# A change to a kernel

A Trainium2 kernel in raw Bass. Each change is traced through the code before it is run; then its result is given, and at the end why.

## The inputs

From the reference program:

~~~python
D_MODEL = 1024
BATCH = 1
SEQ = 256
DEPTH = 2
DN_HEAD_DIM = 128
DN_HEADS = D_MODEL // (2 * DN_HEAD_DIM)
DN_WIDTH = DN_HEADS * DN_HEAD_DIM
DN_CONV = 5
DN_CHUNK = 64
HG_EXPAND = 128
HG_HEAD_DIM = 128
HG_HEADS = D_MODEL // (2 * HG_HEAD_DIM)
HG_KEY_WIDTH = HG_HEADS * HG_EXPAND
HG_VAL_WIDTH = HG_HEADS * HG_HEAD_DIM
HG_CHUNK = 32
D_FF = 2816
FFN_CONV = 3
EPS = 1e-6
IN_SIZES = (3 * DN_WIDTH, DN_WIDTH, 2 * DN_HEADS, 2 * DN_HEADS,
            HG_KEY_WIDTH, HG_KEY_WIDTH, HG_KEY_WIDTH, HG_VAL_WIDTH, HG_VAL_WIDTH,
            D_MODEL, D_MODEL)
IN_COLS = 4 * DN_WIDTH + 4 * DN_HEADS + 3 * HG_KEY_WIDTH + 2 * HG_VAL_WIDTH + 2 * D_MODEL
HEAD_DIM = 64
N_HEADS = D_MODEL // HEAD_DIM
A_KV_HEADS = 4
CMP_BLOCK = 32
CMP_STRIDE = 16
CMP_HIDDEN = 256
SEL_BLOCK = 64
N_SELECT = 16
WINDOW_A = 512
QUERY_BLOCK = 128
B_KV_HEADS = 2
WINDOW_B = 128
N_A_LAYERS = max(1, DEPTH // 2)
CONV_WIDTH = 3
ROPE_THETA = 10000.0
NEG = -1e30
FORCE = 1e6
def setup_inputs(seed=0):
    out = dict(first_inputs(seed))
    for name, value in second_inputs(seed + 1).items():
        if name != "x":
            out[name + "_2"] = value
    return out
def setup_inputs(seed=0):
    import zlib
    import numpy as np
    out = dict(_drawn_inputs(seed))
    spreads = {}
    factors = {'dn_norm': 4.406,
     'hg_norm': 4.816,
     'ffn_conv_bias': 3.147,
     'norm_attn_2': 6.011,
     'norm_ffn_2': 2.77,
     'kv_norm_2': 8.0,
     'b_sinks_2': 9.368,
     'ffn_conv_b_2': 2.82,
     'final_norm_2': 8.061}
    for name, (base, spread) in spreads.items():
        noise = np.random.default_rng([zlib.crc32(name.encode()), seed]).standard_normal(out[name].shape)
        drawn = base * np.exp(spread * noise) if base else spread * noise
        out[name] = jnp.asarray(drawn.astype(out[name].dtype))
    for name, factor in factors.items():
        out[name] = (out[name] * factor).astype(out[name].dtype)
    return out
~~~

## The kernel

This version passes the check below. Parts that the changes do not touch are left out, as marked.

~~~python
import numpy as np
from contextlib import ExitStack
import concourse.bass as bass
from concourse import mybir
F = mybir.dt.float32
R = mybir.dt.float32r
U8 = mybir.dt.uint8
ALU = mybir.AluOpType
ACT = mybir.ActivationFunctionType
AX = mybir.AxisListType.X
NEG = -1e30
EPS = 1e-6
NRAW = 3
# ... lines 14 to 16 left out
    at, n = {}, 0
# ... lines 18 to 22 left out
        at[name] = n
        n += w
    return at, n
CN = {n: i * 128 for i, n in enumerate(
    ["ident", "TU", "TL", "MF", "MZ", "MB", "MP", "ROT"])}
# ... lines 28 to 37 left out
    def up(self, *key, of=None):
        self.n += self.by
        if key:
            self.value[key] = self.n
        if of is not None:
            of.append((self.h, self.n))
        return self.h, self.by
# ... lines 45 to 47 left out
        key = key if isinstance(key, tuple) else (key,)
# ... lines 49 to 52 left out
        self.bank, self.former, self.emptied = {}, {}, {}
# ... lines 54 to 58 left out
        self.bank[key], self.former[key] = i, former
        return self.tiles[i]
    def give(self, *key):
        self.free.append((self.bank[key], key))
    def before(self, *key):
        return self.emptied.get(self.former[key], [])
    def out(self, *key):
        return self.emptied.setdefault(key, []) if self.dry else []
# ... lines 67 to 71 left out
    def wait_ge(self, h, v):
        if v > self.seen.get(id(h), 0):
            self.seen[id(h)] = v
            self.e.wait_ge(h, v)
# ... lines 76 to 78 left out
def v3(x, n):
    return x.rearrange("p (a b) -> p a b", a=n)
def program(nc, a):
    P_AT, P_W = par_layout()
    ctx = ExitStack()
    with ctx:
        def sb(name, w, dt=F):
            return ctx.enter_context(nc.sbuf_tensor(name, [128, w], dt))
        def line(name, by=1):
            lines.append(Line(ctx.enter_context(nc.semaphore(name)), by))
# ... lines 89 to 91 left out
        RAW = sb("RAW", NRAW * 2048)
        XH, XL = sb("XH", 2048, R), sb("XL", 2048, R)
        X = sb("X", 2048)
        C = sb("C", CN_W)
# ... lines 96 to 98 left out
        id16, mb16, mp16 = (M16[:, 128 * j:128 * j + 128] for j in range(3))
        SM = sb("SM", 512)
        ONES = sb("ONES", 128)
        with nc.sbuf_tensor("SB", [128, 13312], F) as SB:
# ... lines 103 to 106 left out
        with nc.sbuf_tensor("SA", [128, 11280], F) as SA:
            pass
        INH, INL = sb("INH", 22 * 256, R), sb("INL", 22 * 256, R)
        ps = Banks([ctx.enter_context(nc.psum_tensor(f"PS{i}", [128, 512], F)) for i in range(8)])
        P, A, V = line("s_pe_group_done"), line("s_act_done"), line("s_dve_done")
        s_x = [line(f"s_x_loaded{i}", 16) for i in range(4)]
        s_par, s_cn, s_mk = line("s_par_loaded", 16), line("s_cn_loaded", 16), line("s_mk_loaded", 16)
        s_raw = [line(f"s_raw_loaded{i}", 16) for i in range(NRAW)]
        s_mv = line("s_mv_loaded", 16)
        s_w2, s_cd, s_out = line("s_w2_loaded", 16), line("s_cd_loaded", 16), line("s_out_stored", 16)
        def par(name, i=0, n=1):
            return PR[:, P_AT[name] + i:P_AT[name] + i + n]
        def cn(name, w=128):
            return C[:, CN[name]:CN[name] + w]
        def fence(*key):
            return P[key], A[key], V[key]
        ident, ones = cn("ident"), ONES[:, :]
# ... lines 124 to 131 left out
        NORM = {"m0": ("mix_norm", 0), "m1": ("mix_norm", 8), "f0": ("ffn_norm", 0), "f1": ("ffn_norm", 8),
                "g0": ("norm_ffn_2", 0), "g1": ("norm_ffn_2", 8), "sk": ("kv_norm_2", 0), "s": ("norm_attn_2", 8)}
        def norm_gain(st, k):
            if st == "n":
                return WFN[:, k:k + 1]
            name, at = NORM[st]
# ... lines 138 to 141 left out
        plan, as_is = [], set()
# ... lines 143 to 171 left out
        for c in range(4):
            plan.append((a["b_w_q"][c], 2048))
        for c in range(4):
            plan.append((a["b_w_out"][c], 2048))
# ... lines 176 to 184 stand in the diff
        def slot_before(i):
            return split[nth[i] - NWS] if nth[i] >= NWS else None
        q_, k_, vt = SA[:, 0:1024], SA[:, 1024:2048], SA[:, 2048:3072]
        it, hq = SA[:, 3072:4096], SA[:, 4096:5120]
        bb = SA[:, 5120:5120 + 8 * 258].rearrange("p (c t) -> p c t", c=8)
        kk_ = SA[:, 7184:9232]
        vf = SA[:, 9232:10256]
# ... lines 192 to 198 stand in the diff
        rq = att
        CV = [SB[:, 0:512], SB[:, 512:1024]]
        AR = [SB[:, 1024:1536], SB[:, 1536:2048]]
# ... lines 202 to 230 stand in the diff
            B = 2 << lv
            hf = B // 2
            for b0 in range(0, 128, B):
                lo, hi = slice(b0, b0 + hf), slice(b0 + hf, b0 + B)
                for rows, cols in ([(hi, lo)] if kind == 0 else [(lo, hi)] if kind == 1 else [(lo, hi), (hi, lo)]):
                    yield out[rows, :, cols], src[rows, :, cols]
        def level_mask(kind, lv):
            return MKv[:, kind, lv].unsqueeze(1).to_broadcast([128, 4, 128])
# ... lines 239 to 286 left out
        def tensor(e):
            w = Waits(e)
            use = iter(range(len(plan)))
            def mm(out, l, r, start, stop):
                return e.matmul(out, l, r, start=start, stop=stop, skip_group_check=True)
            def tr(out, x, k=128):
                return e.transpose(out, x, ident[0:k, 0:k])
            def bank(*key):
                p = ps.take(*key)
                for s in ps.before(*key):
                    w.wait_ge(*s)
                return p
            def chunk():
                i = next(use)
                w.wait_ge(*A["w hi", i])
                w.wait_ge(*V["w lo", i])
                return i, half(WH, i), half(WL, i)
# ... lines 304 to 306 left out
            def feat(key, nk=8, st=None, width=256, xh=XH, xl=XL, xo=0, ready=x_halves, opens=None):
                i, wh, wl = chunk()
                for g in range(0, width // 128, 2):
                    p = bank(*key, g // 2)
                    for k in range(nk):
                        if k == 6 and opens is not None:
                            square_sum(opens)
                        x = slice((xo + k) * 256, (xo + k) * 256 + 256)
                        ready(st, xo + k)
                        for j in range(2):
                            s = slice(k * width + (g + j) * 128, k * width + (g + j) * 128 + 128)
                            o = p[:, j * 256:j * 256 + 256]
                            mm(o, wh[:, s], xh[:, x], k == 0 and j == 0, False)
                            mm(o, wh[:, s], xl[:, x], False, False)
                            last = mm(o, wl[:, s], xh[:, x], False, k == nk - 1)
                    last.then_inc(*P.up("ps", *key, g // 2))
                P.note("w", i)
# ... lines 324 to 383 left out
            def mixer(l):
# ... lines 385 to 429 left out
                for h in range(4):
                    if h < 3:
                        ps.give(st, "f", h + 1, 0)
                    pg, pq = bank(st, "kk", h), bank(st, "kq", h)
                    w.wait_ge(*V["k", st, h // 2])
# ... lines 435 to 442 stand in the diff
                        p = bank(st, "row", h, d)
# ... lines 444 to 452 stand in the diff
                        feat((st, "f", h + 2), st=st)
# ... lines 454 to 459 left out
                def side_placed(g4, lv, side):
                    w.wait_ge(*V["placed", st, g4, lv, side])
                    w.wait_ge(*A["placed", st, g4, lv, side])
                def dn_y(g4, lv):
                    p = bank(st, "y", g4, lv)
# ... lines 465 to 471 stand in the diff
                    w.wait_ge(*A["y", st, g4, lv])
# ... lines 473 to 482 left out
                def hg_mm(n):
# ... lines 484 to 489 left out
                    for s in range(2):
# ... lines 491 to 494 left out
                        last.then_inc(*P.up("ps", st, "hg", n, s))
                        ps.give(st, "hg", n, s)
                def hg_diag():
# ... lines 498 to 501 left out
                    for s in range(2):
                        p = bank(st, "hgd", s)
                        for h in range(4):
# ... lines 505 to 510 stand in the diff
                        dn_y(g4, lv)
# ... lines 512 to 519 left out
                    n += 2
# ... lines 521 to 530 stand in the diff
                    w.wait_ge(*A["att", st])
# ... lines 532 to 535 left out
                    last.then_inc(*P.up("ps", st, "ohg", p_))
                    ps.give(st, "ohg", p_)
                def w_solve(d, j, rhs):
# ... lines 539 to 542 left out
                    last.then_inc(*P.up("ps", st, "ws", d, j))
# ... lines 544 to 549 left out
                for d in range(2):
# ... lines 551 to 587 stand in the diff
                    w.wait_ge(*V["y lo", st, k // 2])
# ... lines 589 to 596 left out
            def down(st, nxt):
                banks = [bank(st, "down", n) for n in range(4)]
                P.note("sq", nxt)
                for c in range(11):
# ... lines 601 to 603 left out
                    for kk, f in order:
                        k = 2 * c + kk
                        xs, ws = slice(k * 256, k * 256 + 256), slice(kk * 1024 + f * 128, kk * 1024 + f * 128 + 128)
# ... lines 607 to 634 left out
            def rope_q(st, c):
                w.wait_ge(*A["q raw", st, c])
                for i in (2 * c, 2 * c + 1):
                    rope_tile((st, "rope q", i), RAWQ[:, i * 256:i * 256 + 256], None, cn("ROT"))
            def nsa():
                st = "n"
                def cmp_in(n, raw_, copied):
                    w.wait_ge(*copied)
                    w.wait_ge(*s_cd["n"])
                    for g in range(4):
                        p = bank(st, "cx", n, g)
                        mm(p[:, 0:256], (d0, d1)[g % 2], raw_[:, (g // 2) * 256:(g // 2) * 256 + 256], True, True) \
                            .then_inc(*P.up("ps", st, "cx", n, g))
# ... lines 648 to 654 stand in the diff
                        last = mm(p[0:60, 0:256], cxv[n][:, 8 * hf + q, :], raw(i)[:, q * 256:q * 256 + 256],
# ... lines 656 to 893 left out
        def scalar(e):
            w = Waits(e)
            at = {"use": 0, "split": 0}
            def act(out, x, f, *key, bias=0.0, scale=1.0, of=None):
                e.activation(out, x, f, bias=bias, scale=scale).then_inc(*A.up(*key, of=of))
            def cp(out, x, *key, of=None):
                e.copy(out, x).then_inc(*A.up(*key, of=of))
            def tables(name):
                e.preload_act_table_set(name)
            def waits(*pairs):
                for s in pairs:
                    w.wait_ge(*s)
            def split_to(c):
                while at["split"] <= min(c, len(plan) - 1):
                    i = at["split"]
# ... lines 909 to 915 stand in the diff
            def chunk():
                at["use"] += 1
                split_to(at["use"] + NWS - 1)
# ... lines 919 to 921 left out
            def rms(st):
                waits(P["ps", "sq", st], V["eps"], V["nw", st])
                act(rs, ps["sq", st][:, 0:256], ACT.Ln, "ln", st, bias=eps, scale=1.0 / 1024, of=ps.out("sq", st))
                w.wait_ge(*A["ln", st])
# ... lines 926 to 939 left out
            def mixer(l):
# ... lines 941 to 950 left out
                for c in range(6):
# ... lines 952 to 963 left out
                    if c == 4 and l == 0:
                        w.wait_ge(*s_cn["cn"])
                chunk()
                finish(5)
                for c in range(2):
# ... lines 969 to 971 left out
                    act(hq[:, s], hq[:, s], ACT.Silu, "hq", st, c)
# ... lines 973 to 983 stand in the diff
                act(gw1, gw1, ACT.Ln, "g ln", st, bias=1.0)
                act(nea, par("a_log", l * 8, 8), ACT.Exp, "nea", st)
# ... lines 986 to 1009 left out
                for j in range(2):
                    w.wait_ge(*P["ps", st, "vt", j])
# ... lines 1012 to 1020 stand in the diff
# ... lines 1021 to 1027 left out
                A.note("f2", st)
# ... lines 1029 to 1034 stand in the diff
                def dn_y(g4, lv):
# ... lines 1036 to 1076 left out
                for lv in range(1, 7):
# ... lines 1078 to 1090 left out
                    if lv > 2:
# ... lines 1092 to 1140 stand in the diff
                    chunk()
                    for n in range(2):
                        s = slice((4 * c + 2 * n) * 256, (4 * c + 2 * n) * 256 + 512)
                        waits(V["merged", st, c, n], P["gates", st])
# ... lines 1145 to 1148 left out
            def down(st, nxt):
# ... lines 1150 to 1153 left out
                for n in range(4):
# ... lines 1155 to 1159 left out
                    if nxt == "n":
                        waits(*fence("sq", nxt))
                        for k in (0, 1):
                            s = slice((2 * n + k) * 256, (2 * n + k) * 256 + 256)
                            act(SQ2[n][:, k * 256:k * 256 + 256], X[:, s], ACT.Square, "sq2", n,
                                scale=par("final_norm", 2 * n + k))
# ... lines 1166 to 1171 left out
            def ffn1(l):
# ... lines 1173 to 1179 left out
                for c in range(11):
# ... lines 1181 to 1185 left out
                    for h in range(2):
                        s = slice(h * 256, h * 256 + 256)
                        f = 2 * c + h
                        act(b[:, s], x[:, s], ACT.Identity, "tap", st, c,
                            bias=par("ffn_conv_bias", l * 22 + f), scale=par("ffn_conv", l * 66 + 22 + f))
# ... lines 1191 to 1391 left out
        def vector(e):
            w = Waits(e)
            at = {"use": 0, "split": 0}
            def tt(out, x, y, op, *key, of=None):
                e.tensor_tensor(out, x, y, op).then_inc(*V.up(*key, of=of))
            def ts(out, x, s1, s2, op0, op1, *key, of=None):
                if op1 is None:
                    e.tensor_scalar(out, x, s1, None, op0).then_inc(*V.up(*key, of=of))
                else:
                    e.tensor_scalar(out, x, s1, s2, op0, op1).then_inc(*V.up(*key, of=of))
            def stt(out, x, s, y, op0, op1, *key, of=None):
                e.scalar_tensor_tensor(out=out, in0=x, scalar=s, in1=y, op0=op0, op1=op1).then_inc(*V.up(*key, of=of))
            def cp(out, x, *key, of=None):
                e.tensor_copy(out, x).then_inc(*V.up(*key, of=of))
            def waits(*pairs):
                for s in pairs:
                    w.wait_ge(*s)
            def low(out, x, hi, *key, of=None):
                tt(out, x, hi.bitcast(F), ALU.subtract, *key, of=of)
# ... lines 1411 to 1418 left out
            def chunk(n=1):
                for _ in range(n):
                    at["use"] += 1
                    split_to(at["use"] + NWS - 2)
# ... lines 1423 to 1452 left out
            def scaled(out, bank, *key):
                w.wait_ge(*P["ps", *bank])
                tt(v3(out, 2), v3(ps[bank][:, :], 2), rs2, ALU.mult, *key, of=ps.out(*bank))
            def turn_rs(st, by):
                w.wait_ge(*P["ps", st, "rsT"])
                ts(rsT, ps[st, "rsT"][:, 0:32].rearrange("p (j n) -> p j n", j=2)[:, :, 0], by, None, ALU.mult, None, "rsT", st,
# ... lines 1459 to 1465 stand in the diff
                for j in range(2):
                    tt(ex[:, 8 * j:8 * j + 8], lb[:, 8 * j:8 * j + 8], m, ALU.subtract, "lb in")
                w.wait_ge(*A["lb exp"])
                tt(s, ex[:, 0:8], ex[:, 8:16], ALU.add, "lb sum")
                w.wait_ge(*V["lb sum"])
                e.reciprocal(s, s).then_inc(*V.up("lb rec"))
                w.wait_ge(*V["lb rec"])
                for j in range(2):
                    tt(ex[:, 8 * j:8 * j + 8], ex[:, 8 * j:8 * j + 8], s, ALU.mult, "lb soft")
                w.wait_ge(*V["lb soft"])
# ... lines 1476 to 1488 left out
            def mixer(l):
# ... lines 1490 to 1492 left out
                def conv(c):
# ... lines 1494 to 1496 left out
                    for n, o in enumerate((-2, 1, 2)):
                        lo, hi = max(0, -o), min(256, 256 - o)
# ... lines 1499 to 1522 left out
                if l == 0:
# ... lines 1524 to 1538 stand in the diff
                tt(gw1, gw1, gw2, ALU.min, "g min", st)
                w.wait_ge(*A["g ln", st])
                stt(gw2, gw2, 0.0, gw1, ALU.max, ALU.add, "g sp", st)
# ... lines 1542 to 1551 stand in the diff
                e.memset(bb[:, :, 0:1], 0.0).then_inc(*V.up("bb0", st))
# ... lines 1553 to 1582 left out
                for h in range(4):
                    if h < 3:
                        forget(h + 1)
# ... lines 1586 to 1614 stand in the diff
                V.note("at", st)
# ... lines 1616 to 1618 left out
                def cpred(out, m, data, *key, of=None):
                    e.copy_predicated(out, m, data).then_inc(*V.up(*key, of=of))
                def blocks_turned(out, x, *key):
                    e.transpose(out, x).then_inc(*V.up(*key))
                def dn_first(g4):
# ... lines 1624 to 1630 stand in the diff
                    d = g4 // 2
                    x = slice(g4 * 512, g4 * 512 + 512)
                    for side, M in ((0, XIv), (1, XTv)):
                        kind = d if side == 0 else 1 - d
                        if side == 1 and lv < 5:
                            w.wait_ge(*V["placed", st, g4, lv, 0])
# ... lines 1637 to 1643 left out
                def hg_exp(n):
# ... lines 1645 to 1647 left out
                    B = 2 << lv
# ... lines 1649 to 1661 left out
                def hg_mul(n):
# ... lines 1663 to 1671 left out
                    B = 2 << lv
# ... lines 1673 to 1676 left out
                def hg_mm(n):
# ... lines 1678 to 1682 left out
                    for s in range(2):
                        waits(P["ps", st, "hg", n, s], A["diag", st])
# ... lines 1685 to 1693 left out
                tt(ZR[2], kk_[:, 0:1024], kk_[:, 1024:2048], ALU.add, "k sum", st)
# ... lines 1695 to 1703 stand in the diff
                    dn_z(2, lv)
                    dn_z(3, lv)
                    n += 2
# ... lines 1707 to 1751 stand in the diff
                        sm = slice(2048 + s.start, 2048 + s.stop)
                        low(INL[:, sm], MG[n], INH[:, sm], "mg lo", st, c, n)
# ... lines 1754 to 1774 left out
            def conv(out, x, t, o, taps, *key):
                w.wait_ge(*A["tap", *key])
                tt(v3(out, 2)[:, :, 1:256], v3(out, 2)[:, :, 1:256], v3(t, 2)[:, :, 0:255], ALU.add, "conv 1", *key)
                lo, hi = max(0, -o), min(256, 256 - o)
# ... lines 1779 to 2124 left out
            scale_x("fin2", "final_norm_2", rs, dst)
# ... lines 2126 to 2138 stand in the diff
            load(0)
            e.dma_start(C[:, :], a["cn"]).then_inc(*s_cn.up("cn"))
# ... lines 2141 to 2157 left out
        ps.dry = False
# ... lines 2159 to 2174 left out
def constants():
# ... lines 2176 to 2178 left out
    cn = np.zeros((128, CN_W), f)
# ... lines 2180 to 2205 left out
    for lv in range(7):
# ... lines 2207 to 2225 left out
    cp = i["a_cmp_pos_2"][0]
# ... lines 2227 to 2232 left out
        pe(cp[0]), pe(cp[1])], axis=1))
# ... lines 2234 to 2271 left out
~~~

## The check

Each version is built for the chip and then run in the instruction-level simulator with its race detector on. The run must end, and the outputs must be finite and agree with the reference within bounds. A version can fail by a data race, a semaphore race, a deadlock, NaN or inf, wrong values, a read of memory that it has not written, or a refusal by the build. The simulator fills memory that was never written with NaN and refuses most reads of bytes that still belong to an earlier tile. The race detector takes semaphore waits and drains, with what follows from them, as order. Queue order serves between TensorE's matmuls and transposes, except in the row-tile case below; on another engine it does not order a compute instruction's write after an earlier compute instruction's read, whatever the distance. It also counts as data races, when nothing orders them, two engines on one PSUM bank and 32-partition quadrant, reads included; two matmuls from different row tiles of one tiling mode into one bank and quadrant; and two Pool instructions in which different Q7 cores both read or both write the same 16 partitions, the cores being counted from each operand's start partition. A wait on an engine's compute instruction covers its earlier compute instructions. Most reads of SBUF or PSUM bytes last written under another tensor's name are refused, padding included.

## Change 1, to the kernel above

~~~diff
--- before.py
+++ after.py
@@ -176,9 +176,17 @@
         ffn_plan(a["f2_in1"], a["f2_out1"])
         split = [i for i in range(len(plan)) if i not in as_is]
         nth = {i: n for n, i in enumerate(split)}
+        MIXERS = (0, 68)
         CD_LOADS = {141: "n", 193: "s"}
+        slot, slot_former, last_in = [], [], [None] * NRAW
+        for i in range(len(plan)):
+            mixing = [b for b in MIXERS if b + 18 <= i < b + 30]
+            s = min(range(NRAW - 1 if mixing else NRAW), key=lambda n: -1 if last_in[n] is None else last_in[n])
+            slot.append(s)
+            slot_former.append(last_in[s])
+            last_in[s] = i
         def raw(i):
-            return RAW[:, (i % NRAW) * 2048:(i % NRAW) * 2048 + plan[i][1]]
+            return RAW[:, slot[i] * 2048:slot[i] * 2048 + plan[i][1]]
         def half(W, i):
             s = (nth[i] % NWS) * 2048
             return W[:, s:s + plan[i][1]]
@@ -192,7 +200,8 @@
         qkv = [SA[:, 0:512], SA[:, 512:1024], SA[:, 1024:1536], SA[:, 1536:2048],
                SA[:, 9232:9744], SA[:, 9744:10256]]
         ZR = [SA[:, 9232:10256], SA[:, 10256:11280], SA[:, 0:1024]]
-        ATd, ATc, QKT = SB[:, 0:2048], SB[:, 2048:3072], SB[:, 3072:6144]
+        AT6 = SB[:, 0:3072].rearrange("p (b h n) -> p b h n", b=6, h=4)
+        QKT = SB[:, 3072:6144]
         XI, XT = SB[:, 6144:8192], SB[:, 8192:10240]
         YBs = [SB[:, 10240:10752], SB[:, 10752:11264], SA[:, 1024:1536], SA[:, 1536:2048]]
         att = SB[:, 11264:13312]
@@ -202,29 +211,32 @@
         TP = [SB[:, 2048:2560], SB[:, 2560:3072]]
         abT = SB[0:16, 2048:2304]
         sg = SM[:, 40:256]
-        beta, nbeta, g_, gc = (v3(sg[:, 16 * j:16 * j + 16], 2) for j in range(4))
-        gw1, gw2, nea = v3(sg[:, 64:80], 2), v3(sg[:, 80:96], 2), sg[:, 96:104]
+        lb_, bg, g_, gc = (v3(sg[:, 16 * j:16 * j + 16], 2) for j in range(4))
+        gw1, gw2, nea = v3(sg[:, 64:96], 2), v3(sg[:, 96:128], 2), sg[:, 128:136]
         gB = XT.rearrange("p (j c n) -> p j c n", j=2, c=8)
         HT = [[SB[:, 6144 + 512 * m:6656 + 512 * m] for m in range(3)],
               [SB[:, 7680:8192], SB[:, 10240:10752], SB[:, 10752:11264]]]
         Dm = [att[:, 384 * n:384 * n + 384] for n in range(4)]
-        ATdv = ATd.rearrange("p (d j h n) -> p d j h n", d=2, j=2, h=4)
-        ATcv = ATc.rearrange("p (d h n) -> p d h n", d=2, h=4)
         QKv = QKT.rearrange("p (d h n) -> p d h n", d=2, h=4)
         MKv = MK[:, :].rearrange("p (k l n) -> p k l n", k=3, l=7)
         XIv, XTv = (x.rearrange("p (g h n) -> p g h n", g=4, h=4) for x in (XI, XT))
-        ATg = ATd.rearrange("p (g h n) -> p g h n", g=4, h=4)
         YBv = [y.rearrange("p (h n) -> p h n", h=4) for y in YBs]
         attv = att.rearrange("p (h s t) -> p h s t", h=4, s=2)
         HGI = [(kind, lv) for lv in (7, 0, 1, 2, 3, 4, 5, 6) for kind in range(2)]
-        Wv = ATdv
         TM = [YBv[0], YBv[1]]
         vtv = vt.rearrange("p (j h n) -> p j h n", j=2, h=4)
         itv = it.rearrange("p (j h n) -> p j h n", j=2, h=4)
         O, rr, sqo = XI, XT, att
-        zg = SA[:, 7680:9728]
-        gt = [SB[:, 0:2048], SB[:, 2048:4096]]
+        zg = RAW[:, 2048 * (NRAW - 1):2048 * NRAW]
+        gt = [SA[:, o:o + 512] for o in (4096, 4608, 5120, 9728, 10240, 10752)] + [SB[:, 0:512], SB[:, 512:1024]]
         MG = [SB[:, 4096:4608], SB[:, 4608:5120]]
+        def at_d(d, j):
+            return AT6[:, 4 - (2 * d + j)]
+        def at_c(d):
+            return AT6[:, 5 if d == 0 else 0]
+        def qk(d, h, part):
+            lo, hi = ((128, 384), (0, 128))[part] if d == 0 else ((0, 256), (256, 384))[part]
+            return QKv[:, d, h, lo:hi]
         def by_act(kind, lv):
             return not (lv < 5 or (kind == 2 and lv == 5))
         def places(out, src, kind, lv):
@@ -435,8 +447,9 @@
                     w.wait_ge(*V["q", st, h // 2])
                     for s in range(2):
                         ks = k_[:, h * 256 + s * 128:h * 256 + s * 128 + 128]
-                        mm(pg[:, s * 256:s * 256 + 256], ks, k_[:, h * 256:h * 256 + 256], True, True)
-                        last = mm(pq[:, s * 256:s * 256 + 256], ks, q_[:, h * 256:h * 256 + 256], True, True)
+                        o = slice(256 - s * 256, 512 - s * 256)
+                        mm(pg[:, o], ks, k_[:, h * 256:h * 256 + 256], True, True)
+                        last = mm(pq[:, o], ks, q_[:, h * 256:h * 256 + 256], True, True)
                     last.then_inc(*P.up("ps", st, "kq", h))
                     for d in range(2):
                         c = 4 * d + h
@@ -444,9 +457,11 @@
                         w.wait_ge(*V["gB", st])
                         x, o, tri_, lo, hi = (0, 1, "TU", slice(0, 128), slice(128, 256)) if d == 0 else \
                             (1, 0, "TL", slice(128, 256), slice(0, 128))
-                        mm(p[:, lo], gB[:, x, c], cn(tri_), True, True)
                         mm(p[:, hi], gB[:, x, c], ones, True, False)
-                        mm(p[:, hi], gB[:, o, c], cn(tri_), False, True).then_inc(*P.up("ps", st, "row", h, d))
+                        mm(p[:, hi], gB[:, o, c], cn(tri_), False, False)
+                        mm(p[:, lo], gB[:, x, c], cn(tri_), False, False)
+                        mm(p[:, lo], *((mb16, id16) if d == 0 else (id16, mb16)), False, True) \
+                            .then_inc(*P.up("ps", st, "row", h, d))
                     for d in range(2):
                         ps.give(st, "row", h, d)
                     if h < 2:
@@ -465,7 +480,7 @@
                     w.wait_ge(*V["at", st])
                     side_placed(g4, lv - 1, 0)
                     for h in range(4):
-                        last = mm(p[:, h * 128:h * 128 + 128], ATg[:, g4, h], XIv[:, g4, h], True, True)
+                        last = mm(p[:, h * 128:h * 128 + 128], at_d(g4 // 2, g4 % 2)[:, h], XIv[:, g4, h], True, True)
                     last.then_inc(*P.up("ps", st, "y", g4, lv))
                     ps.give(st, "y", g4, lv)
                 def dn_z(g4, lv):
@@ -505,6 +520,13 @@
                             last = mm(p[:, h * 128:h * 128 + 128], zv[:, h, s], qv[:, h, s], True, True)
                         last.then_inc(*P.up("ps", st, "hgd", s))
                         ps.give(st, "hgd", s)
+                def zproj(c):
+                    feat((st, "zp", c), st=st)
+                    ps.give(st, "zp", c, 0)
+                def gate(c):
+                    feat((st, "gate", c), st=st)
+                    ps.give(st, "gate", c, 0)
+                zproj(0)
                 n = 0
                 for lv in range(1, 7):
                     for g4 in range(4):
@@ -521,10 +543,9 @@
                     if lv > 2:
                         hg_mm(n)
                         n += 1
+                    if lv < 4:
+                        zproj(lv)
                 P.note("f3", st)
-                def zproj(c):
-                    feat((st, "zp", c), st=st)
-                    ps.give(st, "zp", c, 0)
                 def o_hg(p_):
                     p = bank(st, "ohg", p_)
                     w.wait_ge(*V["att", st])
@@ -551,37 +572,38 @@
                     p = bank(st, "cross", d)
                     w.wait_ge(*A["ws", st, d, d])
                     for h in range(4):
-                        last = mm(p[:, h * 128:h * 128 + 128], ATcv[:, d, h], Wv[:, d, d, h], True, True)
+                        last = mm(p[:, h * 128:h * 128 + 128], at_c(d)[:, h], at_d(d, d)[:, h], True, True)
                     last.then_inc(*P.up("ps", st, "cross", d))
                     ps.give(st, "cross", d)
-                zproj(0)
+                gate(0)
                 for d in range(2):
                     w.wait_ge(*V["tm", st, d])
                     w_solve(d, 1 - d, TM[d])
-                zproj(1)
+                def norms_out(cs):
+                    for c in cs:
+                        p = bank(st, "rr", c)
+                        w.wait_ge(*A["sqo", st, 1 - c // 2])
+                        mm(p[:, :], ones, sqo[:, c * 512:c * 512 + 512], True, True).then_inc(*P.up("ps", st, "rr", c))
+                        ps.give(st, "rr", c)
+                norms_out((2, 3))
+                gate(1)
                 for p_ in range(2):
                     p = bank(st, "o", p_)
                     w.wait_ge(*A["ws", st, 1, 0])
                     for hh in range(2):
                         h = 2 * p_ + hh
                         o = p[:, hh * 256:hh * 256 + 256]
-                        mm(o, Wv[:, 0, 0, h], QKv[:, 0, h, 0:256], True, False)
-                        mm(o[:, 128:256], Wv[:, 0, 1, h], QKv[:, 0, h, 256:384], False, False)
-                        mm(o, Wv[:, 1, 1, h], QKv[:, 1, h, 0:256], False, False)
-                        last = mm(o[:, 0:128], Wv[:, 1, 0, h], QKv[:, 1, h, 256:384], False, True)
+                        mm(o, at_d(0, 0)[:, h], qk(0, h, 0), True, False)
+                        mm(o[:, 128:256], at_d(0, 1)[:, h], qk(0, h, 1), False, False)
+                        mm(o, at_d(1, 1)[:, h], qk(1, h, 0), False, False)
+                        last = mm(o[:, 0:128], at_d(1, 0)[:, h], qk(1, h, 1), False, True)
                     last.then_inc(*P.up("ps", st, "o", p_))
                     ps.give(st, "o", p_)
                 P.note("o", st)
-                zproj(2)
-                for c in (2, 3, 0, 1):
-                    p = bank(st, "rr", c)
-                    w.wait_ge(*A["sqo", st, 1 - c // 2])
-                    mm(p[:, :], ones, sqo[:, c * 512:c * 512 + 512], True, True).then_inc(*P.up("ps", st, "rr", c))
-                    ps.give(st, "rr", c)
-                zproj(3)
-                for c in range(8):
-                    feat((st, "gate", c), st=st)
-                    ps.give(st, "gate", c, 0)
+                gate(2)
+                norms_out((0, 1))
+                for c in range(3, 8):
+                    gate(c)
                 P.note("gates", st)
                 def y_halves(_, k):
                     w.wait_ge(*A["y hi", st, k // 2])
@@ -648,7 +670,7 @@
                         ps.give(st, "cx", n, g)
                 def hidden(n, hf):
                     i = next(use)
-                    w.wait_ge(*s_raw[i % NRAW]["raw", i])
+                    w.wait_ge(*s_raw[slot[i]]["raw", i])
                     w.wait_ge(*V["cx", st, n])
                     p = ps[st, "hid", n]
                     for q in range(8):
@@ -909,7 +931,7 @@
                     at["split"] += 1
                     if i in as_is:
                         continue
-                    w.wait_ge(*s_raw[i % NRAW]["raw", i])
+                    w.wait_ge(*s_raw[slot[i]]["raw", i])
                     if slot_before(i) is not None:
                         w.wait_ge(*P["w", slot_before(i)])
                     cp(half(WH, i), raw(i), "w hi", i)
@@ -973,11 +995,8 @@
                 tables("natural_log_exp_and_others")
                 if l == 0:
                     w.wait_ge(*V["lb in"])
-                    act(SM[:, 144:160], SM[:, 144:160], ACT.Exp, "lb exp")
-                chunk()
-                pv = v3(ps[st, "abT"][:, 0:32], 2)
-                w.wait_ge(*P["ps", st, "abT"])
-                act(gw1, pv[:, :, 0:8], ACT.Exp, "b exp", st, scale=-1.0, of=ps.out(st, "abT"))
+                    act(SM[:, 188:204], SM[:, 188:204], ACT.Exp, "lb exp")
+                chunk()
                 w.wait_ge(*V["g min", st])
                 act(gw1, gw1, ACT.Exp, "g exp", st)
                 w.wait_ge(*A["g exp", st])
@@ -1012,9 +1031,13 @@
                     cp(vt[:, j * 512:j * 512 + 512], ps[st, "vt", j][:, :], "vt", st, j, of=ps.out(st, "vt", j))
                 for h in range(4):
                     for d in range(2):
-                        dm = Dm[(4 * d + h) % 2 + 2 * d]
-                        w.wait_ge(*V["dm", st, h, d])
-                        act(dm, dm, ACT.Exp, "dm", st, h, d)
+                        c = 4 * d + h
+                        dm = Dm[c % 2 + 2 * d]
+                        major, minor = (slice(128, 384), slice(0, 128)) if d == 0 else (slice(0, 256), slice(256, 384))
+                        waits(V["dm", st, h, d], V["bg", st])
+                        act(dm[:, major], ps[st, "row", h, d][:, 0:256], ACT.Exp, "dm", st, h, d, bias=bg[:, d, c:c + 1],
+                            of=ps.out(st, "row", h, d))
+                        act(dm[:, minor], dm[:, minor], ACT.Exp, "dm", st, h, d, bias=lb_[:, 1 - d, c:c + 1])
                     chunk()
                     if h >= 2:
                         c = h - 2
@@ -1029,6 +1052,7 @@
                 f2 = fence("f2", st)
                 waits(*f2)
                 cp(v3(XT, 16), ident.unsqueeze(1).to_broadcast([128, 16, 128]), "ident", st)
+                chunk()
                 def placed(out, src, kind, lv, *key, of):
                     for o, x in places(out, src, kind, lv):
                         cp(o, x, *key, of=of)
@@ -1092,49 +1116,70 @@
                         hg_mm(n)
                         hg_exp(n + 2)
                         n += 1
+                    if lv < 4:
+                        chunk()
                 A.note("f3", st)
                 f3 = fence("f3", st)
                 waits(*f3)
-                def zproj(c):
-                    chunk()
                 def solved(d, j):
                     w.wait_ge(*P["ps", st, "ws", d, j])
-                    cp(Wv[:, d, j], v3(ps[st, "ws", d, j][:, :], 4), "ws", st, d, j, of=ps.out(st, "ws", d, j))
+                    cp(at_d(d, j), v3(ps[st, "ws", d, j][:, :], 4), "ws", st, d, j, of=ps.out(st, "ws", d, j))
                 for d in range(2):
                     solved(d, d)
                 for p_ in range(2):
                     w.wait_ge(*P["ps", st, "ohg", p_])
                     cp(O[:, 1024 + p_ * 512:1536 + p_ * 512], ps[st, "ohg", p_][:, :], "ohg", st, p_, of=ps.out(st, "ohg", p_))
-                zproj(0)
-                for d in range(2):
-                    solved(d, 1 - d)
-                zproj(1)
-                for p_ in range(2):
-                    w.wait_ge(*P["ps", st, "o", p_])
-                    cp(O[:, p_ * 512:p_ * 512 + 512], ps[st, "o", p_][:, :], "o", st, p_, of=ps.out(st, "o", p_))
-                waits(A["o", st, 1], P["o", st])
-                for n, s in enumerate((slice(1024, 2048), slice(0, 1024))):
-                    act(sqo[:, s], O[:, s], ACT.Square, "sqo", st, n)
-                zproj(2)
-                for c in (2, 3, 0, 1):
+                w.wait_ge(*A["ohg", st, 1])
+                act(sqo[:, 1024:2048], O[:, 1024:2048], ACT.Square, "sqo", st, 0)
+                def tanh(c):
+                    w.wait_ge(*V["gate", st, c])
+                    act(gt[c], gt[c], ACT.Tanh, "gate", st, c, scale=0.5)
+                def root(c):
                     s = slice(c * 512, c * 512 + 512)
                     w.wait_ge(*P["ps", st, "rr", c])
                     act(rr[:, s], ps[st, "rr", c][:, :], ACT.Ln, "rr ln", st, c, bias=eps, scale=1.0 / 128, of=ps.out(st, "rr", c))
                     w.wait_ge(*A["rr ln", st, c])
                     act(rr[:, s], rr[:, s], ACT.Exp, "rr", st, c, scale=-0.5)
-                zproj(3)
+                def upper_y(c):
+                    s = slice(c * 512, c * 512 + 512)
+                    w.wait_ge(*V["y", st, c])
+                    cp(INH[:, s], O[:, s], "y hi", st, c)
                 tables("silu_and_others")
-                for c in range(8):
-                    chunk()
-                    if c < 4:
-                        s = slice(c * 512, c * 512 + 512)
-                        w.wait_ge(*V["zp", st, c])
-                        act(zg[:, s], zg[:, s], ACT.Silu, "z silu", st, c)
-                        w.wait_ge(*V["y", st, c])
-                        cp(INH[:, s], O[:, s], "y hi", st, c)
-                    s = slice((c % 4) * 512, (c % 4) * 512 + 512)
-                    w.wait_ge(*V["gate", st, c])
-                    act(gt[c // 4][:, s], gt[c // 4][:, s], ACT.Tanh, "gate", st, c, scale=0.5)
+                for c in range(4):
+                    s = slice(c * 512, c * 512 + 512)
+                    w.wait_ge(*V["zp", st, c])
+                    act(zg[:, s], zg[:, s], ACT.Silu, "z silu", st, c)
+                tables("natural_log_exp_and_others")
+                chunk()
+                for d in range(2):
+                    solved(d, 1 - d)
+                root(2)
+                root(3)
+                chunk()
+                for p_ in range(2):
+                    w.wait_ge(*P["ps", st, "o", p_])
+                    cp(O[:, p_ * 512:p_ * 512 + 512], ps[st, "o", p_][:, :], "o", st, p_, of=ps.out(st, "o", p_))
+                w.wait_ge(*A["o", st, 1])
+                act(sqo[:, 0:1024], O[:, 0:1024], ACT.Square, "sqo", st, 1)
+                chunk()
+                upper_y(2)
+                upper_y(3)
+                root(0)
+                root(1)
+                chunk()
+                tables("silu_and_others")
+                upper_y(0)
+                upper_y(1)
+                chunk()
+                for c in range(4):
+                    tanh(c)
+                chunk()
+                tanh(4)
+                tanh(5)
+                chunk()
+                tanh(6)
+                chunk()
+                tanh(7)
                 tables("natural_log_exp_and_others")
                 for c in range(2):
                     chunk()
@@ -1459,7 +1504,7 @@
                    of=ps.out(st, "rsT"))
             def lower_bounds():
                 lb = PR[:, P_AT["lb"]:P_AT["lb"] + 16]
-                x = SM[:, 136:200]
+                x = SM[:, 180:220]
                 m, ex, s = x[:, 0:8], x[:, 8:24], x[:, 24:32]
                 tt(m, lb[:, 0:8], lb[:, 8:16], ALU.max, "lb max")
                 w.wait_ge(*V["lb max"])
@@ -1524,15 +1569,10 @@
                     lower_bounds()
                 chunk()
                 pv = v3(ps[st, "abT"][:, 0:32], 2)
-                w.wait_ge(*A["b exp", st])
-                ts(gw1, gw1, 1.0, None, ALU.add, None, "b den", st)
-                w.wait_ge(*V["b den", st])
-                e.reciprocal(beta, gw1).then_inc(*V.up("beta", st))
-                w.wait_ge(*V["beta", st])
-                ts(nbeta, beta, -1.0, None, ALU.mult, None, "nbeta", st)
                 dtb = par("dt_bias", l * 8, 8).unsqueeze(1).to_broadcast([128, 2, 8])
                 waits(P["ps", st, "abT"], *f0)
-                tt(gw2, pv[:, :, 8:16], dtb, ALU.add, "g in", st, of=ps.out(st, "abT"))
+                ts(gw2[:, :, 0:8], pv[:, :, 0:8], -1.0, None, ALU.mult, None, "g in", st, of=ps.out(st, "abT"))
+                tt(gw2[:, :, 8:16], pv[:, :, 8:16], dtb, ALU.add, "g in", st, of=ps.out(st, "abT"))
                 w.wait_ge(*V["g in", st])
                 ts(gw1, gw2, -1.0, None, ALU.mult, None, "g neg", st)
                 w.wait_ge(*V["g neg", st])
@@ -1542,10 +1582,14 @@
                 w.wait_ge(*A["nea", st])
                 ts(nea, nea, -1.0, None, ALU.mult, None, "g nea", st)
                 w.wait_ge(*V["g nea", st])
-                tt(g_, gw2, nea.unsqueeze(1).to_broadcast([128, 2, 8]), ALU.mult, "g", st)
+                w.wait_ge(*V["g sp", st])
+                tt(g_, gw2[:, :, 8:16], nea.unsqueeze(1).to_broadcast([128, 2, 8]), ALU.mult, "g", st)
+                ts(lb_, gw2[:, :, 0:8], -1.0, None, ALU.mult, None, "ln beta", st)
                 chunk()
                 w.wait_ge(*P["ps", st, "gc"])
                 cp(gc, v3(ps[st, "gc"][:, 0:16], 2), "gc", st, of=ps.out(st, "gc"))
+                waits(V["gc", st], V["ln beta", st])
+                tt(bg, lb_, gc, ALU.subtract, "bg", st)
                 waits(V["g", st], *f0, *(P["ps", st, "l2", n] for n in range(4)))
                 for j in range(2):
                     cp(gB[:, j], g_[:, j, :].unsqueeze(2).to_broadcast([128, 8, 128]), "gB", st)
@@ -1586,29 +1630,19 @@
                     for d in range(2):
                         c = 4 * d + h
                         p, dm = ps[st, "row", h, d], Dm[c % 2 + 2 * d]
-                        main, minor = (0, 1) if d == 0 else (1, 0)
-                        m0 = C[:, CN["MF"]:CN["MF"] + 256] if d == 0 else C[:, CN["MZ"]:CN["MZ"] + 256]
-                        m1 = cn("MF") if d == 0 else cn("MB")
-                        ms = slice(128, 256) if d == 0 else slice(0, 128)
+                        minor, ms, at, m1 = (slice(0, 128), slice(128, 256), 1, "MF") if d == 0 else \
+                            (slice(256, 384), slice(0, 128), 0, "MB")
                         waits(P["ps", st, "row", h, d], V["gc", st], V["k", st, 1], *([V["pair", st, h - 2, d]] if h > 1 else []))
-                        stt(dm[:, 0:256], p[:, 0:256], gc[:, main, c:c + 1], m0, ALU.subtract, ALU.min, of=ps.out(st, "row", h, d))
-                        stt(dm[:, 256:384], p[:, ms], gc[:, minor, c:c + 1], m1, ALU.subtract, ALU.min, "dm", st, h, d,
+                        stt(dm[:, minor], p[:, ms], gc[:, at, c:c + 1], cn(m1), ALU.subtract, ALU.min, "dm", st, h, d,
                             of=ps.out(st, "row", h, d))
                     for d in range(2):
                         c = 4 * d + h
                         dm, pg, pq = Dm[c % 2 + 2 * d], ps[st, "kk", h], ps[st, "kq", h]
-                        main, minor = (0, 1) if d == 0 else (1, 0)
-                        dg, cr = (slice(0, 128), slice(128, 256)) if d == 0 else (slice(128, 256), slice(0, 128))
-                        go, gm = main * 256, minor * 256 + (128 if d == 0 else 0)
-                        nb, bt = nbeta[:, main, c:c + 1], beta[:, main, c:c + 1]
-                        nb1, bt1 = nbeta[:, minor, c:c + 1], beta[:, minor, c:c + 1]
-                        waits(A["dm", st, h, d], P["ps", st, "kq", h], V["nbeta", st])
-                        stt(ATdv[:, d, main, h], pg[:, go + dg.start:go + dg.stop], nb, dm[:, dg], ALU.mult, ALU.mult)
-                        stt(ATcv[:, d, h], pg[:, go + cr.start:go + cr.stop], nb, dm[:, cr], ALU.mult, ALU.mult)
-                        stt(ATdv[:, d, minor, h], pg[:, gm:gm + 128], nb1, dm[:, 256:384], ALU.mult, ALU.mult, of=ps.out(st, "kk", h))
-                        stt(QKv[:, d, h, 0:256], pq[:, go:go + 256], bt, dm[:, 0:256], ALU.mult, ALU.mult)
-                        stt(QKv[:, d, h, 256:384], pq[:, gm:gm + 128], bt1, dm[:, 256:384], ALU.mult, ALU.mult,
-                            "pair", st, h, d, of=ps.out(st, "kq", h))
+                        o = slice(128, 512) if d == 0 else slice(0, 384)
+                        b = slice(3, 6) if d == 0 else slice(0, 3)
+                        waits(A["dm", st, h, d], P["ps", st, "kq", h])
+                        stt(AT6[:, b, h], v3(pg[:, o], 3), -1.0, v3(dm, 3), ALU.mult, ALU.mult, "pair", st, h, d, of=ps.out(st, "kk", h))
+                        tt(QKv[:, d, h], pq[:, o], dm, ALU.mult, "pair", st, h, d, of=ps.out(st, "kq", h))
                     chunk()
                     if h < 3:
                         rest(h + 1)
@@ -1624,7 +1658,7 @@
                     d = g4 // 2
                     x = slice(g4 * 512, g4 * 512 + 512)
                     w.wait_ge(*A["ident", st])
-                    cpred(XTv[:, g4], level_mask(1 - d, 0), ATg[:, g4], "placed", st, g4, 0, 1)
+                    cpred(XTv[:, g4], level_mask(1 - d, 0), at_d(d, g4 % 2), "placed", st, g4, 0, 1)
                     w.wait_ge(*V["placed", st, g4, 0, 1])
                     blocks_turned(XI[:, x], XT[:, x], "placed", st, g4, 0, 0)
                 def dn_z(g4, lv):
@@ -1695,9 +1729,17 @@
                 hg_exp(0)
                 hg_exp(1)
                 hg_mul(0)
+                def zproj(c):
+                    scaled(zg[:, c * 512:c * 512 + 512], (st, "zp", c, 0), "zp", st, c)
+                def gate(c):
+                    scaled(gt[c], (st, "gate", c, 0), "gate", st, c)
+                chunk()
+                w.wait_ge(*V["w lo", MIXERS[l] + 17])
                 n = 0
                 for lv in range(1, 7):
                     hg_step(n)
+                    if lv < 5:
+                        zproj(lv - 1)
                     dn_z(0, lv)
                     dn_z(1, lv)
                     hg_step(n + 1)
@@ -1707,45 +1749,65 @@
                     if lv > 2:
                         hg_step(n)
                         n += 1
+                    if lv < 4:
+                        chunk()
                 V.note("f3", st)
                 f3 = fence("f3", st)
                 for d in range(2):
                     waits(P["ps", st, "cross", d], *f3, A["vt", st, 1])
                     tt(TM[d], v3(ps[st, "cross", d][:, :], 4), vtv[:, 1 - d], ALU.add, "tm", st, d, of=ps.out(st, "cross", d))
-                def zproj(c):
-                    chunk()
-                    scaled(zg[:, c * 512:c * 512 + 512], (st, "zp", c, 0), "zp", st, c)
-                for c in range(4):
-                    zproj(c)
+                def output(c):
+                    s = slice(c * 512, c * 512 + 512)
+                    gain = par("dn_norm", l) if c < 2 else par("hg_norm", l)
+                    waits(A["rr", st, c], A["z silu", st, c])
+                    stt(O[:, s], O[:, s], gain, rr[:, s], ALU.mult, ALU.mult, "o n", st, c)
+                    w.wait_ge(*V["o n", st, c])
+                    tt(O[:, s], O[:, s], zg[:, s], ALU.mult, "y", st, c)
+                def lower_y(c):
+                    s = slice(c * 512, c * 512 + 512)
+                    w.wait_ge(*A["y hi", st, c])
+                    low(INL[:, s], O[:, s], INH[:, s], "y lo", st, c)
+                chunk()
+                gate(0)
+                output(2)
+                output(3)
+                chunk()
+                gate(1)
+                chunk()
+                gate(2)
+                lower_y(2)
+                lower_y(3)
+                output(0)
+                output(1)
+                chunk()
+                gate(3)
+                lower_y(0)
+                lower_y(1)
+                chunk()
+                gate(4)
+                chunk()
+                gate(5)
                 w.wait_ge(*P["o", st])
-                for c in range(8):
-                    chunk()
-                    scaled(gt[c // 4][:, (c % 4) * 512:(c % 4) * 512 + 512], (st, "gate", c, 0), "gate", st, c)
-                    if c < 4:
-                        s = slice(c * 512, c * 512 + 512)
-                        gain = par("dn_norm", l) if c < 2 else par("hg_norm", l)
-                        w.wait_ge(*A["rr", st, c])
-                        stt(O[:, s], O[:, s], gain, rr[:, s], ALU.mult, ALU.mult, "o n", st, c)
-                        waits(V["o n", st, c], A["z silu", st, c])
-                        tt(O[:, s], O[:, s], zg[:, s], ALU.mult, "y", st, c)
-                        w.wait_ge(*A["y hi", st, c])
-                        low(INL[:, s], O[:, s], INH[:, s], "y lo", st, c)
+                chunk()
+                gate(6)
+                chunk()
+                gate(7)
                 for c in range(2):
                     chunk()
                     w.wait_ge(*A["gate", st, 7])
                     for n in range(2):
                         s = slice((4 * c + 2 * n) * 256, (4 * c + 2 * n) * 256 + 512)
                         w.wait_ge(*P["ps", st, "bdn", c, n])
-                        stt(gt[0][:, s], gt[0][:, s], 1.0, ps[st, "bdn", c, n][:, :], ALU.add, ALU.mult, "m dn", st, c, n,
+                        stt(gt[2 * c + n], gt[2 * c + n], 1.0, ps[st, "bdn", c, n][:, :], ALU.add, ALU.mult, "m dn", st, c, n,
                             of=ps.out(st, "bdn", c, n))
                     chunk()
                     for n in range(2):
                         s = slice((4 * c + 2 * n) * 256, (4 * c + 2 * n) * 256 + 512)
                         w.wait_ge(*P["ps", st, "bhg", c, n])
-                        stt(gt[1][:, s], gt[1][:, s], 1.0, ps[st, "bhg", c, n][:, :], ALU.add, ALU.mult, "m hg", st, c, n,
+                        stt(gt[4 + 2 * c + n], gt[4 + 2 * c + n], 1.0, ps[st, "bhg", c, n][:, :], ALU.add, ALU.mult, "m hg", st, c, n,
                             of=ps.out(st, "bhg", c, n))
                         waits(V["m hg", st, c, n], *([A["mg hi", st, 0, n], V["mg lo", st, 0, n]] if c else [P["o", st]]))
-                        tt(MG[n], gt[0][:, s], gt[1][:, s], ALU.add, "merged", st, c, n)
+                        tt(MG[n], gt[2 * c + n], gt[4 + 2 * c + n], ALU.add, "merged", st, c, n)
                     for n in range(2):
                         s = slice((4 * c + 2 * n) * 256, (4 * c + 2 * n) * 256 + 512)
                         waits(A["mg hi", st, c, n], P["gates", st])
@@ -2126,13 +2188,16 @@
         def sync(e):
             w = Waits(e)
             def load(i):
-                j = i - NRAW
-                if j >= 0 and j in as_is:
+                j = slot_former[i]
+                for l in range(2):
+                    if j == MIXERS[l] + 17:
+                        w.wait_ge(*V["y", f"m{l}", 1])
+                if j in as_is:
                     w.wait_ge(*P["w", j])
-                elif j >= 0:
+                elif j is not None:
                     w.wait_ge(*A["w hi", j])
                     w.wait_ge(*V["w lo", j])
-                e.dma_start(raw(i), plan[i][0]).then_inc(*s_raw[i % NRAW].up("raw", i))
+                e.dma_start(raw(i), plan[i][0]).then_inc(*s_raw[slot[i]].up("raw", i))
             e.dma_start(PR[:, :], a["par"]).then_inc(*s_par.up("par"))
             for n in range(4):
                 e.dma_start(X[:, 512 * n:512 * n + 512], a["xt"][:, 512 * n:512 * n + 512]).then_inc(*s_x[n].up("x"))
~~~

### Trace

1. Hunks in order.
- Plan: `slot[i]` replaces `i % NRAW`; RAW slot 2 is withheld for chunks b+18..b+29, b in (0, 68).
- SB: `AT6` replaces ATd/ATc. SM: `lb_, bg`, wider gw1/gw2, `nea` moved. `zg` moves to RAW slot 2; `gt` becomes 8 pieces in SA and SB.
- PE: kk/kq halves swapped; row bank gains a bf16 mask matmul; zproj moves into the level loop; gates interleave with cross, rr and o.
- : "b exp" gone; `dm` major part read directly from the row bank; `chunk()` calls moved; tail reordered.
- DVE: lower_bounds moves to SM 180:220; `bg` added; one `stt` per row bank; zproj, gate, output reordered.
- Sync: `load` follows `slot_former`, with a new wait on `V["y", m, 1]`.

2. SM layout. `sg` starts at SM 40. lb_ 40:56, bg 56:72, g_ 72:88, gc 88:104, gw1 104:136, gw2 136:168, nea 168:176. `x = SM[180:220]` gives ex 188:204, matching the ACT "lb exp". No overlap. The bound softmax reads ex in place; its remaining lines (1476-1488) are left out.

3. Slots. With `i % 3` up to chunk 17, chunk 17 is in slot 2. Chunks 18..29 alternate slots 0, 1. Chunk 30 takes slot 2 with former 17, so `load(30)` waits `V["y","m0",1]`, the last DVE `output`, which follows the silu writes through `A["z silu"]`. In mixer 1, at i=68 the ring has last_in 28, 29, 30 carried on: 31→0, 32→1, 33→2, so again slot = i%3... check: 30→2, 33→2, so slot 2 holds multiples of 3. Chunk 85 = 68+17: 85 mod 3 = 1 gives slot 0 (31→0). Slot 2 last holds 84. Then the former of slot 2's next load is 84, not 85. Chunk 85 sits in slot 0; chunk 86 takes slot 1 (former 83), chunk 87 takes slot 0 with former 85. So `load(87)` waits `V["y","m1",1]`, and `load(98)` into slot 2 has former 84 and carries no y wait.

4. Recheck of step 3. Chunks 15→0, 16→1, 17→2. Window: 18→0, 19→1, …, 28→0, 29→1. Chunk 30: last_in = (28, 29, 17), minimum slot 2. Chunk 31: (28, 29, 30) gives slot 0; 32→1; 33→2. Slot 2 gets 30+3k: 84. Slot 0 gets 31+3k: 85. Slot 1: 83. Window 86..97 uses slots 0, 1: last_in (85, 83), so 86→1, 87→0 with j=85. The test `j == MIXERS[1] + 17` is met at i=87. The count stands, as `as_is` does not alter `slot`.

5. Does `load(87)` waiting on `V["y","m1",1]` close a cycle? Chunk 87 = b+19 lies early in the window that spans zproj and gates (4 zproj + 8 gate = 12 chunks, consistent with b+18..b+29 up to a shift for prefetch). `output(1)` waits `A["z silu", st, 1]` and `A["rr", st, 1]`. rr 1 follows PE `norms_out((0, 1))`, issued after `gate(2)`, which uses the seventh chunk after zproj(0). DVE waits `V["w lo", b+17]` before zproj(0), meaning chunk b+17 is split by then. Whether zproj(0) uses b+16, b+17 or b+18, gate(2) uses a chunk b+22..b+24, above 87. Its load stands behind `load(87)` on the sync queue, whose `wait_ge` blocks the sequencer. PE `chunk()` for chunk 87 waits `A["w hi", 87]`, which waits `s_raw[0]["raw", 87]`, which waits `V["y","m1",1]`, which waits PE past gate(2). The exact chunk number of zproj(0) depends on the left-out plan lines; ACT splits to `use + NWS - 1`, so it would need to be far below 81 for gate(2) to stay under 87. The window and the DVE wait place it at about b+16..18. The cycle holds: layer 1's mixer hangs.

6. Anything earlier must fail in mixer 0, so its new accesses follow.

7. Row bank, ACT and DVE. DVE `stt(dm[:, minor], p[:, ms]…)` marks `V["dm"]`; ACT waits `V["dm", st, h, d]` before reading `ps[row][:, 0:256]`. DVE waited on `P["ps", row]`, so ACT is ordered behind both. The ACT read is listed in `ps.out`. No bank collision. ACT writes `dm[major]` after DVE's wait on `V["pair", h-2, d]`, covered through `V["dm"]`. `A["dm"]` is raised twice; the key keeps the later value, covering both. The two ACT ops touch disjoint columns.

8. Row flags. First `mm(p[:, hi], …, True)` clears the bank's bits; the lo write without start overwrites, and the mask matmul accumulates. The Trainium skill (PSUM — Partial Sum Buffer) states that start clears the whole bank and that a later matmul overwrites where the bit is clear. For d=0 the major part holds lo (diagonal, masked) and hi (cross). pg swapped: s=0 at 256:512, s=1 at 0:256; o=128:512 gives (k1·k1, k0·k0, k0·k1), matching dm (minor, diag, cross) and AT6 3, 4, 5 = at_d(0,1), at_d(0,0), at_c(0). For d=1, 0:384 gives (k1·k0, k1·k1, k0·k0): AT6 0, 1, 2 = at_c(1), at_d(1,1), at_d(1,0). These agree. The mask contents are in left-out lines.

9. `bg`. DVE waits `V["gc"]`, `V["ln beta"]`; ACT waits `V["bg"]`. `lb_` follows `V["g sp"]`. The bank `ps[st, "abT"]` is read only by DVE now.

10. `zg` in mixer 0. First write after `V["w lo", 17]`; `low` reads the hi part, so it follows ACT's read of raw(17) (the DVE split lines are left out). The DMA into raw(17) precedes. Writes and reads go under the name RAW. For mixer 1, w lo 85 also covers 84.

11. `gt` writes. gt0, gt1 cover `hq`, gt2 part of `bb`, gt3..5 cover ZR; all are written after DVE waited the f3 fence. gt0 versus PE's o_hg reads: those use `it` (3072:4096) and att. gt6, gt7 cover AT6 block 0 and 1, after `w.wait_ge(*P["o", st])`. `sqo[:, 1024:2048]` overwrites att after `A["ohg", 1]`, which waited PE ohg 1; `sqo[:, 0:1024]` after `A["o", 1]`. `rr` is XT, written after the solve (0..1, d) reads by way of PE order and `P["ps", rr]`. `O[0:1024]` copies follow P o banks. INH writes by `upper_y` follow `V["y"]`, far after f3.

12. Mixer 0 cycles. ACT root(2) needs PE norms_out after w_solve, needing `V["tm"]`, ready before DVE gate(0). DVE output(2) waits rr 2, which needs no gate(1). PE gate(1) bank reuse and weight splits: chunk counts match (ACT 1+3+8, DVE 1+3+8). `load(30)` waits y 1, which needs chunks only up to gate(2) or (3), under 30; ACT `chunk()` lookahead to 30 comes after root(1) unless NWS is large, which is not printed.

13. Weighing. No race or unwritten read shows in mixer 0 in the printed lines. Chunk 85 is not in slot 2, so in mixer 1 the y wait falls on chunk 87, a chunk that y itself needs, on every schedule. The missing guard on `load(98)` into `zg` would be a race but lies behind the hang. The forecast is a deadlock.

Verdict before the run: it deadlocks (chance of passing: 4 in 100).

### Result

The version deadlocked.

~~~text
DeadlockException: Deadlock detected!
simulate(): machine quiescent with 52 timeline(s) still parked — deadlock:
  core 0 I-14673: parked on SemWait { wait: SyncWait { sync_type: semaphore, id: 110, ant_name: Some("s_raw_loaded0"), wait_mode: sem_ge_imm, wait_value: Some(512), wait_reg: None }, receive_overhead_ns: 4 }
  core 0 I-17308: parked on SemWait { wait: SyncWait { sync_type: semaphore, id: 100, ant_name: Some("s_pe_group_done"), wait_mode: sem_ge_imm, wait_value: Some(238), wait_reg: None }, receive_overhead_ns: 7 }
  core 0 I-19215: parked on SemWait { wait: SyncWait { sync_type: semaphore, id: 96, ant_name: Some("barrier_Pool_Activation_PE_DVE_SP_gather"), wait_mode: sem_ge_imm, wait_value: Some(4), wait_reg: None }, receive_overhead_ns: 8 }
[cut]
~~~

## Trying a fix

Steps 4 and 5 found it. `s_raw_loaded0` at 512 is 32 loads of 16: six up to chunk 15, six for 18 to 28, nineteen for 31 to 85, then chunk 87. The guard belongs on the first load back into slot 2, chunk b+30.

~~~diff
--- before.py
+++ after.py
@@ -2191,5 +2191,5 @@
                 j = slot_former[i]
                 for l in range(2):
-                    if j == MIXERS[l] + 17:
+                    if i == MIXERS[l] + 30:
                         w.wait_ge(*V["y", f"m{l}", 1])
                 if j in as_is:
~~~

Chunks 30 and 98 both take slot 2, with formers 17 and 84, so each waits for the last read of `zg`; chunk 87 waits only for the splits of 85. The DVE wait on `w lo` 85 also covers 84. Mixer 0 keeps the order with which the run reached chunk 87. What may still show is a fault after that point: a race over the moved `gt` pieces, or wrong values, behind left-out lines. Chance of passing: 77 in 100.

The patched version passed the check.

The run confirms that the deadlock is gone and no other fault shows in the simulator; the patched version was not run on a chip. The patch cures the fault: `load(98)`, the next DMA into slot 2, now waits for the last read of `zg`, while `load(30)` keeps its wait. It gives up no part of the change. `MIXERS[l] + 30` still repeats the window's end by hand.

## Why change 1 failed

The rule comes from the code: a borrowed slot's guard belongs on the next load into that slot. `if j == MIXERS[l] + 17` takes chunk b+17 to be the last in slot 2, true for b = 0 only: for b = 68 chunk 85 sits in slot 0, and slot 2 last holds 84. Before the change `zg` lay in SA, so `load` needed no wait on `V["y"]`.

A chip would hang as well (not run): the Trainium skill (DMA: Bandwidth & Descriptors) states that a semaphore wait for a DMA happens on the issuing sequencer before dispatch, so no later load passes it and the cycle holds on every schedule.

The trace in hindsight. Steps 3 to 5 decided it, by the real cause. Step 5's "the seventh chunk after zproj(0)" is false: `gate(2)` uses the sixth after it, as the step's own b+22..b+24 assumes. Step 3's "slot = i%3" is false (31 goes to slot 0) and was corrected there. Step 5 inferred the chunk number of `zproj(0)` from the window, and the sizes suggest that its b+16..b+18 is too high: of a layer's 68 chunks, 33 likely go to the FFN, 8 to the branch and output projections, 8 to the gates and 4 to `zproj`, which leaves `zproj(0)` at b+15 and `gate(2)` at b+21 = 89, still above 87. Steps 8, 10, 11 and 12 rested on left-out lines. That mixer 0 got through settles step 12's doubt about `NWS`. Step 13's "would be a race" for `load(98)` is most likely false. `load(97)` stands before it on the sync queue and waits for `V["w lo", 95]`. With `gate(2)` at 89, the DVE splits at most to chunk 88 + `NWS` before `output(1)`, so only an `NWS` of 7 or more would let chunk 95 be split first. Seven slots of `WH` and `WL` would take 112 KiB per partition beside the 144 KiB of `RAW`, `XH`, `XL`, `X`, `SB` and `SA`, more than the SBUF holds. The order therefore most likely stood already, and the patch states it directly; `NWS` itself is not printed.

To carry over. When a fixed `i % N` buffer ring is replaced by an assignment that skips a slot for a stretch, recompute the slot of every hard-coded chunk index after the first stretch. Check that each wait keyed on such an index lands on a load that the awaited event does not itself need.
